# A change to a kernel

A Trainium2 kernel in Tile for eight cores. Each change is traced through the code before it is run; then its result is given, and at the end why.

## The inputs

From the reference program:

~~~python
D_MODEL = 1024
BATCH = 1
SEQ = 128
DEPTH = 1
DEC_BATCH = 1
DEC_SEQ = 512
PAST_LEN = 128
GRID_W = 64
N_FOURIER_GROUPS = 4
FOURIER_GROUP_W = 128
D_FOURIER = N_FOURIER_GROUPS * FOURIER_GROUP_W
N_HEADS = 4
DK_HEAD = 128
DV_HEAD = 256
DK_TOT = N_HEADS * DK_HEAD
DV_TOT = N_HEADS * DV_HEAD
GATE_RANK = 16
GATE_TEMP = 16.0
CHUNK = 32
D_FF = 2816
N_MOD = 9
RMS_EPS = 1e-6
POS_BASE = 10000.0
IN_COLS = D_FOURIER + 2 * DK_TOT + 2 * DV_TOT + 2 * GATE_RANK + 2 * D_MODEL
kernel_name = "hybrid_fnet_gla_macaron_dit_step"
_drawn_inputs = setup_float32
def setup_float32(seed: int = 0) -> dict:
    key = jax.random.key(0)
    ks = jax.random.split(key, 32)
    L, D = DEPTH, D_MODEL
    def nrm(k, shape, scale):
        return jax.random.normal(k, shape, jnp.float32) * scale
    def gain(k, shape):
        return 1.0 + 0.02 * jax.random.normal(k, shape, jnp.float32)
    st_shape = (DEC_BATCH, L, N_HEADS, DK_HEAD, DV_HEAD)
    return {
        "x_prompt": nrm(ks[0], (BATCH, SEQ, D), 1.0),
        "x_sample": nrm(ks[1], (DEC_BATCH, DEC_SEQ, D), 1.0),
        "state_gla_fwd": nrm(ks[2], st_shape, 1.0),
        "state_gla_bwd": nrm(ks[3], st_shape, 1.0),
        "c": nrm(ks[4], (DEC_BATCH, D), 1.0),
        "c_ctx": nrm(ks[5], (D,), 1.0),
        "w_ada": nrm(ks[6], (L, D, N_MOD * D), D ** -0.5),
        "b_ada": nrm(ks[7], (L, N_MOD * D), 0.02),
        "norm_ffn1": gain(ks[8], (L, D)),
        "w_ffn1_gate": nrm(ks[9], (L, D, D_FF), D ** -0.5),
        "w_ffn1_up": nrm(ks[10], (L, D, D_FF), D ** -0.5),
        "w_ffn1_down": nrm(ks[11], (L, D_FF, D), D_FF ** -0.5),
        "norm_mix": gain(ks[12], (L, D)),
        "w_in": nrm(ks[13], (L, D, IN_COLS), D ** -0.5),
        "w_alpha_fwd": nrm(ks[14], (L, GATE_RANK, DK_TOT), GATE_RANK ** -0.5),
        "b_alpha_fwd": nrm(ks[15], (L, DK_TOT), 0.1),
        "w_alpha_bwd": nrm(ks[16], (L, GATE_RANK, DK_TOT), GATE_RANK ** -0.5),
        "b_alpha_bwd": nrm(ks[17], (L, DK_TOT), 0.1),
        "gla_norm": gain(ks[18], (L, DV_TOT)),
        "w_proj_fourier": nrm(ks[19], (L, D_FOURIER, D), D_FOURIER ** -0.5),
        "w_proj_gla": nrm(ks[20], (L, DV_TOT, D), DV_TOT ** -0.5),
        "w_out": nrm(ks[21], (L, D, D), D ** -0.5),
        "norm_ffn2": gain(ks[22], (L, D)),
        "w_ffn2_gate": nrm(ks[23], (L, D, D_FF), D ** -0.5),
        "w_ffn2_up": nrm(ks[24], (L, D, D_FF), D ** -0.5),
        "w_ffn2_down": nrm(ks[25], (L, D_FF, D), D_FF ** -0.5),
        "final_norm": gain(ks[26], (D,)),
    }
def setup_float32(seed=0):
    import zlib
    import numpy as np
    out = dict(_drawn_inputs(seed))
    spreads = {}
    factors = {'state_gla_fwd': 58.955,
     'state_gla_bwd': 49.054,
     'norm_ffn1': 6.811,
     'norm_mix': 3.625,
     'gla_norm': 34.552,
     'norm_ffn2': 20.63,
     'final_norm': 7.837,
     'b_alpha_bwd': 2.691}
    for name, (base, spread) in spreads.items():
        noise = np.random.default_rng([zlib.crc32(name.encode()), seed]).standard_normal(out[name].shape)
        drawn = base * np.exp(spread * noise) if base else spread * noise
        out[name] = __import__('jax').numpy.asarray(drawn.astype(out[name].dtype))
    for name, factor in factors.items():
        out[name] = (out[name] * factor).astype(out[name].dtype)
    return out
def setup_inputs():
    return {k: jnp.asarray(v).astype(jnp.bfloat16) for k, v in setup_float32(0).items()}
~~~

## The kernel

This version passes the check below.

~~~python
import numpy as np
import ml_dtypes
from concourse import mybir
import concourse.bass as bass
ALL8 = ("core_a", "core_b", "hbm")
BF = mybir.dt.bfloat16
F32 = mybir.dt.float32
A = mybir.AluOpType
AF = mybir.ActivationFunctionType
RG = [list(range(8))]
D = 1024
NT = 640
EPS = 1e-6
S1 = (0, 256)
S2 = (256, 256)
PR = (512, 128)
def input_shard_spec():
    return {
        "c": (None, ALL8),
        "c_ctx": (ALL8,),
        "w_ada": (None, ALL8, None),
        "x_prompt": (None, None, ALL8),
        "x_sample": (None, None, ALL8),
        "norm_ffn1": (None, ALL8),
        "norm_mix": (None, ALL8),
        "norm_ffn2": (None, ALL8),
        "final_norm": (ALL8,),
        "gla_norm": (None, ALL8),
        "w_ffn1_gate": (None, None, ALL8),
        "w_ffn1_up": (None, None, ALL8),
        "w_ffn1_down": (None, ALL8, None),
        "w_ffn2_gate": (None, None, ALL8),
        "w_ffn2_up": (None, None, ALL8),
        "w_ffn2_down": (None, ALL8, None),
        "w_proj_fourier": (None, None, ALL8),
        "w_proj_gla": (None, None, ALL8),
        "w_out": (None, ALL8, None),
    }
def _consts():
    bf = ml_dtypes.bfloat16
    c = {}
    t = np.arange(512)
    n_freq = D // 4
    omega = (10000.0 ** (-np.arange(n_freq, dtype=np.float64) / n_freq))
    ra = (t // 64)[:, None] * omega
    ca = (t % 64)[:, None] * omega
    pos = np.concatenate([np.sin(ra), np.cos(ra), np.sin(ca), np.cos(ca)], axis=-1)
    c["pos"] = np.ascontiguousarray(pos.T.reshape(8, 128, 512)).astype(np.float32)
    c["ident"] = np.eye(128).astype(bf)
    w = np.arange(128)
    dw = np.zeros((2, 128, 128))
    for half in range(2):
        wo = half * 64 + np.arange(64)
        ang = 2 * np.pi * np.outer(w, wo) / 128
        dw[half, :, 0:64] = np.cos(ang)
        dw[half, :, 64:128] = -np.sin(ang)
    c["dftw"] = dw.astype(bf)
    ang = 2 * np.pi * (np.outer(t, t) % 512) / 512
    ds = np.stack([np.cos(ang), np.sin(ang)]) / 256.0
    c["dfts"] = np.ascontiguousarray(ds.reshape(2, 4, 128, 512).transpose(2, 0, 1, 3)).astype(bf)
    ang = 2 * np.pi * (np.outer(w, w) % 128) / 128
    dp = np.stack([np.cos(ang), np.sin(ang)]) / 128.0
    c["dftp"] = np.ascontiguousarray(dp.transpose(1, 0, 2)).astype(bf)
    j = np.arange(128)[:, None]
    i = np.arange(128)[None, :]
    M = np.zeros((128, 2, 514))
    le = (j <= i).astype(float)
    ge = (j >= i).astype(float)
    ref = np.where(i < 64, 31, 95)
    M[:, 0, 0:128] = le - (j <= ref)
    M[:, 0, 128:256] = le
    M[:, 0, 256:384] = (j <= 95) - le
    M[:, 0, 384:448] = (j <= 31) - le[:, 0:64]
    M[:, 0, 512] = (j[:, 0] > 95)
    M[:, 0, 513] = 1
    ref = np.where(i < 64, 32, 96)
    M[:, 1, 0:128] = ge - (j >= ref)
    M[:, 1, 128:256] = ge
    M[:, 1, 256:384] = (j >= 32) - ge
    M[:, 1, 448:512] = (j >= 96) - ge[:, 64:128]
    M[:, 1, 512] = (j[:, 0] < 32)
    M[:, 1, 513] = 1
    c["cum"] = (M / 16.0).astype(bf)
    mk = np.zeros((128, 2, 2, 128), np.uint16)
    mk[:, :, 0, :] = (j <= i)[:, None, :]
    mk[:, :, 1, :] = (j >= i)[:, None, :]
    c["mask"] = mk
    sel = np.zeros((8, 128, 8))
    for p in range(8):
        sel[p, :, (p // 2) * 2:(p // 2) * 2 + 2] = 1
    c["sel"] = sel.astype(np.float32)
    return c
def kernel(tc, ins, outs):
    nc = tc.nc
    from contextlib import ExitStack
    es = ExitStack()
    ET = mybir.EngineType
    es.enter_context(tc.manual_schedule(engines={ET.PE, ET.Activation, ET.Pool, ET.SP}))
    C = {k: nc.inline_tensor(v, name="c_" + k) for k, v in _consts().items()}
    c2 = es.enter_context(tc.sbuf_pool(name="cp", bufs=1)).tile([2, 128], BF, name="c2")
    nc.scalar.preload_act_table(AF.Silu)
    nc.sync.dma_start(out=c2[0:1, :], in_=ins["c"][0:1, :])
    nc.sync.dma_start(out=c2[1:2, :], in_=ins["c_ctx"][:].rearrange("(o d) -> o d", o=1))
    pid = nc.sync.partition_id()
    pd = nc.sync.snap(pid * 128, min_val=0, max_val=896)
    hd = nc.sync.snap((pid // 2) * 128, min_val=0, max_val=384)
    hv = nc.sync.snap((pid % 2) * 128, min_val=0, max_val=128)
    hidx = nc.sync.snap(pid // 2, min_val=0, max_val=3)
    par = nc.sync.snap(pid % 2, min_val=0, max_val=1)
    sb = es.enter_context(tc.sbuf_pool(name="sb", bufs=1))
    wk = es.enter_context(tc.sbuf_pool(name="wk", bufs=2))
    dgp = es.enter_context(tc.sbuf_pool(name="dgp", bufs=5))
    pp = es.enter_context(tc.tile_pool(name="pp", bufs=8, space=bass.MemoryType.PSUM))
    def T(shape, dt, name):
        return sb.tile(shape, dt, name=name)
    def ps():
        return pp.tile([128, 512], F32, name="ps", tag="ps")
    def psb():
        return pp.tile([128, 1024], BF, name="psb", tag="ps")
    mm = nc.tensor.matmul
    V = nc.vector
    ACT = nc.scalar.activation
    X = mybir.AxisListType.X
    pend = []
    def ld(t, out, in_, window=None):
        if window is not None:
            while len(pend) > window:
                nc.sync.keepalive_nop([nc.sync.lower_ap(pend.pop(0))])
        nc.sync.dma_start(out=out, in_=in_)
        pend.append(out)
    lda = nc.scalar.dma_start
    ident = T([128, 128], BF, "ident")
    xin = T([128, 5, 128], BF, "xin")
    vrows = T([14, 128], BF, "vrows")
    og = T([128, NT], F32, "og")
    posT = og[:, 0:512]
    wada = T([128, 9, 1024], BF, "wada")
    wada_v = ins["w_ada"][0].rearrange("p (m c) -> p m c", c=1024)
    wg = T([128, 8, 384], BF, "wg")
    wu = T([128, 8, 384], BF, "wu")
    wd = T([128, 3, 1024], BF, "wd")
    nc.gpsimd.memset(wg[:, :, 352:384], 0.0)
    nc.gpsimd.memset(wu[:, :, 352:384], 0.0)
    nc.gpsimd.memset(wd[96:128, 2, :], 0.0)
    lda(out=xin[:, 0:4, :], in_=ins["x_sample"][0].rearrange("(t p) d -> p t d", p=128))
    lda(out=ident[:], in_=C["ident"][:, :])
    lda(out=xin[:, 4, :], in_=ins["x_prompt"][0])
    ld(og, posT, C["pos"][bass.ds(pid, 1), :, :].rearrange("o p t -> (o p) t"))
    ld(wada, wada[:, 0:2, :], wada_v[:, 0:2, :])
    def ld_vecs():
        ld(vrows, vrows[0:9, :], ins["b_ada"][0, :].rearrange("(m c) -> m c", c=1024)[:, bass.ds(pd, 128)])
        for n, k in enumerate(("norm_ffn1", "norm_mix", "norm_ffn2", "gla_norm")):
            ld(vrows, vrows[9 + n:10 + n, :], ins[k][0:1, :])
        ld(vrows, vrows[13:14, :], ins["final_norm"][:].rearrange("(o d) -> o d", o=1))
    def ld_gu(t, k, **kw):
        ld(t, t[:, :, 0:352], ins[k][0].rearrange("(k p) f -> p k f", p=128), **kw)
    def ld_down(k, **kw):
        ld(wd, wd[:, 0:2, :], ins[k][0, 0:256, :].rearrange("(k p) d -> p k d", p=128), **kw)
        ld(wd, wd[0:96, 2, :], ins[k][0, 256:352, :], **kw)
    win_v = ins["w_in"][0].rearrange("(k p) c -> p k c", p=128)
    wf = T([128, 8, 128], BF, "wf")
    dftw = T([128, 128], BF, "dftw")
    wtok = T([128, 8, 288], BF, "wtok")
    wdm = T([128, 8, 5, 128], BF, "wdm")
    wal = T([33, 256], BF, "wal")
    nc.gpsimd.memset(wal[:], 0.0)
    cum = T([128, 2, 514], BF, "cum")
    mask = T([128, 2, 2, 128], mybir.dt.uint16, "mask")
    dftp = T([128, 2, 128], BF, "dftp")
    s0 = T([128, 2, 128], BF, "s0")
    dfts = T([128, 2, 4, 512], BF, "dfts")
    sel = T([128, 8], F32, "sel")
    wpf = T([64, 8, 128], BF, "wpf")
    wpg = T([128, 8, 128], BF, "wpg")
    wo = T([128, 1024], BF, "wo")
    W = dict(window=2)
    ld_gu(wg, "w_ffn1_gate")
    ld_vecs()
    def gate(t):
        nc.gpsimd.memset(t, 0.0)
    def rest_loads():
        ld(wada, wada[:, 2:5, :], wada_v[:, 2:5, :], **W)
        ld(wf, wf[:], win_v[:, :, bass.ds(hd, 128)], **W)
        ld(dftw, dftw[:], C["dftw"][bass.ds(par, 1), :, :].rearrange("o p t -> (o p) t"), **W)
        ld(wtok, wtok[:, :, 0:128], win_v[:, :, bass.ds(pd + 1536, 128)], **W)
        ld(wtok, wtok[:, :, 256:288], win_v[:, :, 3584:3616], **W)
        def ld_dm(n, off):
            ld(wdm, wdm[:, :, n, :], win_v[:, :, bass.ds(off, 128)], **W)
        ld_dm(0, hd + 512)
        ld_dm(1, hd + 1024)
        ld(wal, wal[0:16, 0:128], ins["w_alpha_fwd"][0, :, bass.ds(hd, 128)], **W)
        ld(wal, wal[16:32, 128:256], ins["w_alpha_bwd"][0, :, bass.ds(hd, 128)], **W)
        ld(wal, wal[32:33, 0:128], ins["b_alpha_fwd"][:, bass.ds(hd, 128)], **W)
        ld(wal, wal[32:33, 128:256], ins["b_alpha_bwd"][:, bass.ds(hd, 128)], **W)
        ld_dm(2, pd + 2560)
        ld_dm(3, pd + 3616)
        ld_dm(4, pd + 4640)
        ld(cum, cum[:], C["cum"][:, :, :], **W)
        ld(mask, mask[:], C["mask"][:, :, :, :], **W)
        ld(dftp, dftp[:], C["dftp"][:, :, :], **W)
        ld(sel, sel[:], C["sel"][bass.ds(pid, 1), :, :].rearrange("o p t -> (o p) t"), **W)
        for n, k in enumerate(("state_gla_fwd", "state_gla_bwd")):
            ld(s0, s0[:, n, :], ins[k][0, 0, bass.ds(hidx, 1), :, bass.ds(hv, 128)].rearrange("o p v -> (o p) v"), **W)
        ld(wada, wada[:, 5:9, :], wada_v[:, 5:9, :], **W)
        ld(wpf, wpf[:], ins["w_proj_fourier"][0].rearrange("(r p) c -> p r c", p=64), **W)
        ld(wpg, wpg[:], ins["w_proj_gla"][0].rearrange("(r p) c -> p r c", p=128), **W)
        ld(wo, wo[:], ins["w_out"][0], **W)
        ld(dfts, dfts[:], C["dfts"][:, :, :, :], **W)
    hT = T([128, 8, NT], BF, "hT")
    a2 = T([128, 8, NT], BF, "a2")
    oR = T([128, 8, NT], BF, "oR")
    mR = T([64, 8, NT], BF, "mR")
    stR = T([128, 8, 2, 128], BF, "stR")
    ssR = T([128, 4, 8, 5], F32, "ssR")
    modR = T([128, 8, 9, 2], F32, "modR")
    shR = T([128, 8, 2], BF, "shR")
    ones = T([128, 128], BF, "ones")
    V.memset(ones[:], 1.0)
    mean = T([128, 2], BF, "mean")
    V.memset(mean[:, 0:1], 1.0 / D)
    V.memset(mean[:, 1:2], 1.0 / 256)
    mhalf = T([128, 5], F32, "mhalf")
    nc.gpsimd.memset(mhalf[:], -0.5)
    shared = [t[:] for t in (hT, a2, oR, mR, stR, ssR, modR, shR)]
    cc = es.enter_context(tc.collective(replica_groups=RG, shared_outs=shared, sems=48))
    sems = list(cc.sems)
    def xch(out, in_, **kw):
        s = sems.pop(0)
        inc = cc.remote_dma_broadcast_einops(out, in_, remote_sem=s, **kw)
        cc.wait_inc(s, inc, acquire=[out])
    def gather(out, in_):
        xch(out, in_, repeat="R p f -> S p R f")
    def alltoall(out, in_):
        xch(out, in_, rearrange="R p (S) f -> S p (R) f")
    sc4 = T([128, 2, 2], BF, "sc4")
    vT = T([128, 14], F32, "vT")
    mods = T([128, 9, 2], F32, "mods")
    gsc = T([128, 3, 2], F32, "gsc")
    gts = T([128, 3, 2], F32, "gts")
    modS = T([128, 8, 9, 2], F32, "modS")
    def cond():
        pt = psb()
        nc.tensor.transpose(pt[:, 0:2], c2[:], ident[0:2, 0:2])
        scf = T([128, 2], F32, "scf")
        ACT(scf[:], pt[:, 0:2], AF.Silu)
        V.tensor_copy(sc4[:, :, 0], scf[:])
        V.tensor_tensor(sc4[:, :, 1], scf[:], sc4[:, :, 0], A.subtract)
    def vecs():
        pt = psb()
        nc.tensor.transpose(pt[:, 0:14], vrows[:], ident[0:14, 0:14])
        V.tensor_copy(vT[:], pt[:, 0:14])
    def ada(m0, m1):
        p = ps()
        n = m1 - m0
        for m in range(m0, m1):
            for r in range(8):
                o = ((m - m0) * 8 + r) * 4
                mm(p[:, o:o + 4], wada[:, m, r * 128:(r + 1) * 128], sc4[:].rearrange("p s h -> p (s h)"), start=True, stop=True)
        V.tensor_reduce(modS[:, :, m0:m1, :].rearrange("p r m s -> p m r s"),
                        p[:, 0:n * 32].rearrange("p (m r s h) -> p m r s h", m=n, r=8, s=2), X, A.add)
        alltoall(modR[:, :, m0:m1, :].rearrange("p r m s -> p r (m s)"), modS[:, :, m0:m1, :].rearrange("p r m s -> p r (m s)"))
    def ada_recv(m0, m1):
        n = m1 - m0
        V.tensor_reduce(mods[:, m0:m1, :], modR[:, :, m0:m1, :].rearrange("p r m s -> p m s r"), X, A.add)
        V.tensor_tensor(mods[:, m0:m1, :], mods[:, m0:m1, :], vT[:, m0:m1].unsqueeze(2).to_broadcast([128, n, 2]), A.add)
    def mk_gsc(n):
        V.tensor_scalar(gsc[:, n, :], mods[:, 3 * n + 1, :], 1.0, vT[:, 9 + n:10 + n], A.add, A.mult)
    xT = T([128, NT], F32, "xT")
    hs = T([128, NT], BF, "hs")
    ssl = T([128, 4, 5], F32, "ssl")
    rstd = T([128, 4, 5], F32, "rstd")
    def ssq_cols(p, sq, nt, head):
        for t in range(nt):
            mm(p[:, t:t + 1], sq[:, t * 128:(t + 1) * 128], mean[:, head:head + 1], start=True, stop=True)
    def square(src, w):
        sq = wk.tile([128, 512], BF, name="sq")
        ACT(sq[:, 0:w], src, AF.Square)
        return sq
    def ssq_send(slot, sq, p0, w, head=0):
        t0, nt = p0 // 128, w // 128
        p = ps()
        ssq_cols(p, sq, nt, head)
        V.tensor_scalar(ssl[:, slot, t0:t0 + nt], p[:, 0:nt], EPS / (2 if head else 8), None, A.add)
        gather(ssR[:, slot, :, t0:t0 + nt], ssl[:, slot, t0:t0 + nt])
    def rstd_pre(slot, p0, w, head=False):
        t0, nt = p0 // 128, w // 128
        src = ssR[:, slot, :, t0:t0 + nt]
        if head:
            V.tensor_tensor(src, src, sel[:].unsqueeze(2).to_broadcast([128, 8, nt]), A.mult)
        r = rstd[:, slot, t0:t0 + nt]
        V.tensor_reduce(r, src.rearrange("p r t -> p t r"), X, A.add)
        nc.gpsimd.tensor_tensor(r, r, mhalf[:, 0:nt], A.pow)
        dgs = []
        for t in range(nt):
            dg = dgp.tile([128, 128], BF, name="dg")
            V.tensor_scalar(dg[:], ident[:], rstd[:, slot, t0 + t:t0 + t + 1], None, A.mult)
            dgs.append(dg)
        return dgs
    def rstd_bc(dgs):
        pb = ps()
        for t, dg in enumerate(dgs):
            mm(pb[:, t * 128:(t + 1) * 128], ones[:], dg[:], start=True, stop=True)
        return pb
    def st_of(p0):
        return 1 if p0 >= 512 else 0
    def h_send(n, p0, w, pb):
        st = st_of(p0)
        xr = wk.tile([128, 256], F32, name="xr")
        V.tensor_tensor(xr[:, 0:w], xT[:, p0:p0 + w], pb[:, 0:w], A.mult)
        V.tensor_scalar(hs[:, p0:p0 + w], xr[:, 0:w], gsc[:, n, st:st + 1], mods[:, 3 * n, st:st + 1], A.mult, A.add)
        gather(hT[:, :, p0:p0 + w], hs[:, p0:p0 + w])
    def sum_resid(n, p0, w):
        p = ps()
        for r in range(8):
            mm(p[:, 0:w], ident[:], a2[:, r, p0:p0 + w], start=(r == 0), stop=(r == 7))
        st = st_of(p0)
        V.scalar_tensor_tensor(xT[:, p0:p0 + w], p[:, 0:w], gts[:, n, st:st + 1], xT[:, p0:p0 + w], A.mult, A.add)
    part = T([128, 8, NT], BF, "part")
    hid = T([128, 3, NT], BF, "hid")
    def proj(p, o, wt, f, p0, w):
        for k in range(8):
            mm(p[:, o:o + w], wt[:, k, f * 128:(f + 1) * 128], hT[:, k, p0:p0 + w], start=(k == 0), stop=(k == 7))
    def gu(p0, w, rb=None, bt=None):
        st = st_of(p0)
        groups = [(0, 1), (2,)] if w == 256 else [(0, 1, 2)]
        for fs in groups:
            n = len(fs)
            f0 = fs[0]
            pg = ps()
            for i, f in enumerate(fs):
                proj(pg, i * w, wg, f, p0, w)
            gv = pg[:, 0:n * w].rearrange("p (f w) -> p f w", f=n)
            if n == 1:
                pu, uo = pg, w
            else:
                pu, uo = None, 0
                sgt = None
            sg = wk.tile([128, 512], BF, name="sg")
            sv = sg[:, 0:n * w].rearrange("p (f w) -> p f w", f=n)
            def act_gate():
                if rb is None:
                    ACT(sv, gv, AF.Silu)
                else:
                    tg = wk.tile([128, 512], BF, name="tg")
                    tv = tg[:, 0:n * w].rearrange("p (f w) -> p f w", f=n)
                    V.tensor_tensor(tv, gv, rb.unsqueeze(1).to_broadcast([128, n, w]), A.mult)
                    for i, f in enumerate(fs):
                        ACT(sv[:, i, :], tv[:, i, :], AF.Silu, bias=bt[:, f, 0, st:st + 1])
            if n > 1:
                act_gate()
                yield
                pu = ps()
            for i, f in enumerate(fs):
                proj(pu, uo + i * w, wu, f, p0, w)
            if n == 1:
                act_gate()
            uv = pu[:, uo:uo + n * w].rearrange("p (f w) -> p f w", f=n)
            hv_ = hid[:, f0:f0 + n, p0:p0 + w]
            if rb is None:
                V.tensor_tensor(hv_, uv, sv, A.mult)
            else:
                tu = wk.tile([128, 512], BF, name="tu")
                tv2 = tu[:, 0:n * w].rearrange("p (f w) -> p f w", f=n)
                V.tensor_tensor(tv2, uv, rb.unsqueeze(1).to_broadcast([128, n, w]), A.mult)
                for i, f in enumerate(fs):
                    V.scalar_tensor_tensor(hv_[:, i, :], tv2[:, i, :], bt[:, f, 1, st:st + 1], sv[:, i, :], A.add, A.mult)
            yield
    def evac(n, out, in_):
        if n % 2:
            nc.scalar.copy(out, in_)
        else:
            V.tensor_copy(out, in_)
    def down(p0, w):
        g = 512 // w
        for b in range(8 // g):
            p = ps()
            for i in range(g):
                d = b * g + i
                for f in range(3):
                    mm(p[:, i * w:(i + 1) * w], wd[:, f, d * 128:(d + 1) * 128], hid[:, f, p0:p0 + w], start=(f == 0), stop=(f == 2))
            evac(b, part[:, b * g:(b + 1) * g, p0:p0 + w], p[:].rearrange("p (d w) -> p d w", d=g))
            yield
        alltoall(a2[:, :, p0:p0 + w], part[:, :, p0:p0 + w])
    def run(gen, n=None):
        if n is None:
            for _ in gen:
                pass
        else:
            for _ in range(n):
                next(gen, None)
    sr = T([128, NT], BF, "sr")
    rg = T([128, 3, NT], BF, "rg")
    ega, egb = rg[:, 1, :], rg[:, 2, :]
    QK = T([128, 5, 2, 128], BF, "QK")
    tok = T([128, 5, 288], BF, "tok")
    def fold():
        wfT = T([128, 8, 128], BF, "wfT")
        pf = psb()
        for k in range(8):
            nc.tensor.transpose(pf[:, k * 128:(k + 1) * 128], wf[:, k, :], ident[:])
        V.tensor_copy(wfT[:].rearrange("p a b -> p (a b)"), pf[:])
        yield
        for g in range(2):
            p = ps()
            for k in range(4):
                mm(p[:, k * 128:(k + 1) * 128], wfT[:, g * 4 + k, :], dftw[:], start=True, stop=True)
            nc.scalar.copy(wtok[:, g * 4:g * 4 + 4, 128:256], p[:].rearrange("p (a b) -> p a b", a=4))
    def mix_tok(t):
        p = ps()
        for k in range(8):
            mm(p[:, 0:288], hT[:, k, t * 128:(t + 1) * 128], wtok[:, k, :], start=(k == 0), stop=(k == 7))
        nc.scalar.copy(tok[:, t, :], p[:, 0:288])
    def dmaj(p, n, p0, w):
        for k in range(8):
            mm(p[:, 0:w], wdm[:, k, n, :], hT[:, k, p0:p0 + w], start=(k == 0), stop=(k == 7))
    def mix_qk(p0, w):
        t0, nt = p0 // 128, w // 128
        p = ps()
        dmaj(p, 0, p0, w)
        V.tensor_scalar(QK[:, t0:t0 + nt, 0, :], p[:, 0:w].rearrange("p (t i) -> p t i", i=128), 128.0 ** -0.5, None, A.mult)
        p = ps()
        dmaj(p, 1, p0, w)
        V.tensor_copy(QK[:, t0:t0 + nt, 1, :], p[:, 0:w].rearrange("p (t i) -> p t i", i=128))
    def gate_act(p0, w, src):
        ACT(sr[:, p0:p0 + w], src[0], AF.Silu)
        ACT(ega[:, p0:p0 + w], src[1], AF.Tanh, scale=0.5)
        ACT(egb[:, p0:p0 + w], src[2], AF.Tanh, scale=0.5)
    def mix_rg(p0, w, direct):
        for n in range(3):
            p = ps()
            dmaj(p, 2 + n, p0, w)
            if direct:
                dst = sr[:, p0:p0 + w] if n == 0 else rg[:, n, p0:p0 + w]
                ACT(dst, p[:, 0:w], AF.Tanh if n else AF.Silu, scale=0.5 if n else 1.0)
            else:
                nc.scalar.copy(rg[:, n, p0:p0 + w], p[:, 0:w])
            yield
    aT = T([33, NT], BF, "aT")
    nc.gpsimd.memset(aT[32:33, :], 1.0)
    la = T([128, 5, 256], BF, "la")
    def mix_a(p0, w):
        pa = psb()
        for t in range(w // 128):
            nc.tensor.transpose(pa[0:32, t * 128:(t + 1) * 128], tok[:, p0 // 128 + t, 256:288], ident[:])
        V.tensor_copy(aT[0:32, p0:p0 + w], pa[0:32, 0:w])
    def mix_la(t):
        p = ps()
        mm(p[:, 0:256], aT[:, t * 128:(t + 1) * 128], wal[:], start=True, stop=True)
        ab = wk.tile([128, 256], F32, name="ab")
        ACT(ab[:], p[:, 0:256], AF.Abs)
        ACT(ab[:], ab[:], AF.Exp, scale=-1.0)
        ACT(ab[:], ab[:], AF.Ln, bias=1.0)
        V.scalar_tensor_tensor(la[:, t, :], p[:, 0:256], 0.0, ab[:], A.min, A.subtract)
    mS = T([64, NT], BF, "mS")
    def dft_p():
        p = ps()
        for cs in range(2):
            mm(p[0:64, 0:128], tok[:, 4, 128 + 64 * cs:192 + 64 * cs], dftp[:, cs, :], start=(cs == 0), stop=(cs == 1))
        V.tensor_copy(mS[:, 512:640], p[0:64, 0:128])
        gather(mR[:, :, 512:640], mS[:, 512:640])
    def dft_s():
        p = ps()
        for cs in range(2):
            for k in range(4):
                mm(p[0:64, :], tok[:, k, 128 + 64 * cs:192 + 64 * cs], dfts[:, cs, k, :], start=(cs == 0 and k == 0), stop=(cs == 1 and k == 3))
        V.tensor_copy(mS[:, 0:512], p[0:64, :])
        gather(mR[:, :, 0:512], mS[:, 0:512])
    esc = T([128, 5, 2, 2], F32, "esc")
    E = T([128, 5, 2, 512], BF, "E")
    S = T([128, 5, 2, 128], BF, "S")
    nc.gpsimd.memset(S[:], 0.0)
    kT = T([128, 5, 2, 128], BF, "kT")
    BIG = 3.0e37
    dS = {}
    def skip(t, dr):
        return (dr == 0 and t == 3) or (dr == 1 and t == 0)
    def gla_cum(t):
        p = ps()
        for dr in range(2):
            mm(p[:, 2 * dr:2 * dr + 2], la[:, t, dr * 128:(dr + 1) * 128], cum[:, dr, 512:514], start=True, stop=True)
        pe = p
        for dr in range(2):
            p = ps()
            mm(p[:], la[:, t, dr * 128:(dr + 1) * 128], cum[:, dr, 0:512], start=True, stop=True)
            ACT(E[:, t, dr, :], p[:], AF.Exp)
        ACT(esc[:, t].rearrange("p b c -> p (b c)"), pe[:, 0:4], AF.Exp)
        for c, clamp, x in ((256, True, 1), (384, True, 1), (0, True, 0), (128, False, 0)):
            e = E[:, t, :, c:c + 128]
            m = QK[:, t, x, :].unsqueeze(1).to_broadcast([128, 2, 128])
            if clamp:
                V.scalar_tensor_tensor(e, e, BIG, m, A.min, A.mult)
            else:
                V.tensor_tensor(e, e, m, A.mult)
    def gla_scores(t):
        pk = psb()
        for dr in range(2):
            if not skip(t, dr):
                nc.tensor.transpose(pk[:, dr * 128:(dr + 1) * 128], E[:, t, dr, 256:384], ident[:])
        d0, d1 = (1 if skip(t, 0) else 0), (1 if skip(t, 1) else 2)
        nc.scalar.copy(kT[:, t, d0:d1, :].rearrange("p a b -> p (a b)"), pk[:, d0 * 128:d1 * 128])
        p = ps()
        for dr in range(2):
            iF, iH = (64, 0) if dr == 0 else (0, 64)
            for o, i0 in ((256, iF), (384, iH)):
                mm(p[:, dr * 128 + i0:dr * 128 + i0 + 64], E[:, t, dr, o:o + 128], E[:, t, dr, i0:i0 + 64], start=True, stop=True)
        V.copy_predicated(S[:, t, :, :].rearrange("p a b -> p (a b)"), mask[:, 0, :, :].rearrange("p a b -> p (a b)"), p[:, 0:256])
    def gla_dS(t):
        p = ps()
        for dr in range(2):
            if skip(t, dr):
                continue
            mm(p[:, dr * 128:(dr + 1) * 128], kT[:, t, dr, :], tok[:, t, 0:128], start=True, stop=True)
            d = T([128, 128], BF if t == 4 else F32, f"dS{t}_{dr}")
            V.tensor_scalar(d[:], p[:, dr * 128:(dr + 1) * 128], esc[:, t, dr, 0:1], None, A.mult)
            dS[t, dr] = d
    st = {}
    stb = {(0, 0): s0[:, 0, :], (3, 1): s0[:, 1, :]}
    def gla_step(a, b, dr):
        cur = stb[a, dr] if (a, dr) in ((0, 0), (3, 1)) else st[a, dr]
        nx = T([128, 128], F32, f"st{b}_{dr}")
        V.scalar_tensor_tensor(nx[:], cur, esc[:, a, dr, 1:2], dS[a, dr][:], A.mult, A.add)
        nb = T([128, 128], BF, f"stb{b}_{dr}")
        nc.scalar.copy(nb[:], nx[:])
        st[b, dr] = nx[:]
        stb[b, dr] = nb[:]
    def gla_out(ts):
        p = ps()
        for i, t in enumerate(ts):
            mms = [(tok[:, t, 0:128], S[:, t, 0, :]), (tok[:, t, 0:128], S[:, t, 1, :])]
            if t < 4:
                mms += [(stb[t, 0], E[:, t, 0, 128:256]), (stb[t, 1], E[:, t, 1, 128:256])]
            for n, (l, r) in enumerate(mms):
                mm(p[:, i * 128:(i + 1) * 128], l, r, start=(n == 0), stop=(n == len(mms) - 1))
        p0, w = ts[0] * 128, len(ts) * 128
        sq = square(p[:, 0:w], w)
        V.scalar_tensor_tensor(og[:, p0:p0 + w], p[:, 0:w], vT[:, 12:13], sr[:, p0:p0 + w], A.mult, A.mult)
        return sq
    oS = T([128, NT], BF, "oS")
    def o_send(p0, w, pb):
        V.tensor_tensor(oS[:, p0:p0 + w], og[:, p0:p0 + w], pb[:, 0:w], A.mult)
        gather(oR[:, :, p0:p0 + w], oS[:, p0:p0 + w])
    u = T([128, NT], BF, "u")
    ua = T([128, NT], BF, "ua")
    def branch_a(p0, w):
        p = ps()
        for r in range(8):
            mm(p[:, 0:w], wpf[:, r, :], mR[:, r, p0:p0 + w], start=(r == 0), stop=(r == 7))
        V.scalar_tensor_tensor(ua[:, p0:p0 + w], ega[:, p0:p0 + w], 1.0, p[:, 0:w], A.add, A.mult)
    def branch_b(p0, w):
        p = ps()
        for r in range(8):
            mm(p[:, 0:w], wpg[:, r, :], oR[:, r, p0:p0 + w], start=(r == 0), stop=(r == 7))
        ub = wk.tile([128, 256], BF, name="ub")
        V.scalar_tensor_tensor(ub[:, 0:w], egb[:, p0:p0 + w], 1.0, p[:, 0:w], A.add, A.mult)
        V.tensor_tensor(u[:, p0:p0 + w], ua[:, p0:p0 + w], ub[:, 0:w], A.add)
    def merge(p0, w):
        g = 512 // w
        for b in range(8 // g):
            p = ps()
            for i in range(g):
                d = b * g + i
                mm(p[:, i * w:(i + 1) * w], wo[:, d * 128:(d + 1) * 128], u[:, p0:p0 + w], start=True, stop=True)
            evac(b, part[:, b * g:(b + 1) * g, p0:p0 + w], p[:].rearrange("p (d w) -> p d w", d=g))
        alltoall(a2[:, :, p0:p0 + w], part[:, :, p0:p0 + w])
    rbS = T([128, NT], F32, "rbS")
    def x_send(p0, w):
        s_ = st_of(p0)
        V.tensor_scalar(hs[:, p0:p0 + w], xT[:, p0:p0 + w], gsc[:, 2, s_:s_ + 1], None, A.mult)
        gather(hT[:, :, p0:p0 + w], hs[:, p0:p0 + w])
    def rb_recv(p0, w, pb):
        V.tensor_copy(rbS[:, p0:p0 + w], pb[:, 0:w])
    bt = T([128, 3, 2, 2], F32, "bt")
    shS = T([128, 2], BF, "shS")
    def sh_send():
        V.tensor_copy(shS[:], mods[:, 6, :])
        gather(shR[:], shS[:])
    def sh_proj():
        p = ps()
        for f in range(3):
            for n, wt in enumerate((wg, wu)):
                o = (f * 2 + n) * 2
                for k in range(8):
                    mm(p[:, o:o + 2], wt[:, k, f * 128:(f + 1) * 128], shR[:, k, :], start=(k == 0), stop=(k == 7))
        V.tensor_copy(bt[:].rearrange("p f n s -> p (f n s)"), p[:, 0:12])
    yS = T([128, 5, 128], BF, "yS")
    yR = oR[:].rearrange("p r f -> p (r f)").rearrange("p (t r f) -> p t r f", t=5, r=8)
    def final_out(p0, w, pb):
        yT = wk.tile([128, 256], BF, name="yT")
        V.scalar_tensor_tensor(yT[:, 0:w], xT[:, p0:p0 + w], vT[:, 13:14], pb[:, 0:w], A.mult, A.mult)
        t0, nt = p0 // 128, w // 128
        py = psb()
        for t in range(nt):
            nc.tensor.transpose(py[:, t * 128:(t + 1) * 128], yT[:, t * 128:(t + 1) * 128], ident[:])
        nc.scalar.copy(yS[:, t0:t0 + nt, :], py[:, 0:w].rearrange("p (t i) -> p t i", i=128))
        xch(yR[:, t0:t0 + nt, :, :], yS[:, t0:t0 + nt, :], repeat="R p t f -> S p t R f")
        for t in range(t0, t0 + nt):
            dst = outs[1][0, t * 128:(t + 1) * 128, :] if t < 4 else outs[0][0]
            nc.sync.dma_start(out=dst, in_=yR[:, t].rearrange("p r f -> p (r f)"))
    def warm(n):
        for _ in range(n):
            p = ps()
            mm(p[:], ones[:], dummy[:], start=True, stop=True)
    dummy = T([128, 512], BF, "dummy")
    V.memset(dummy[:], 0.0)
    def xsl(q):
        return xT[:, q[0]:q[0] + q[1]]
    warm(4)
    px = psb()
    for t in range(5):
        nc.tensor.transpose(px[:, t * 128:(t + 1) * 128], xin[:, t, :], ident[:])
    V.tensor_tensor(xT[:, 0:512], px[:, 0:512], posT, A.add)
    nc.scalar.copy(xT[:, 512:640], px[:, 512:640])
    cond()
    warm(4)
    sqa = square(xT[:, 0:512], 512)
    sqb = square(xT[:, 512:640], 128)
    p = ps()
    ssq_cols(p, sqa, 4, 0)
    ssq_cols(p[:, 4:5], sqb, 1, 0)
    V.tensor_scalar(ssl[:, 0, :], p[:, 0:5], EPS / 8, None, A.add)
    gather(ssR[:, 0, :, :], ssl[:, 0, :])
    gate(wu[0:1, 0, 0:1])
    ld_gu(wu, "w_ffn1_up")
    ada(0, 2)
    vecs()
    warm(4)
    dgs = rstd_pre(0, 0, 640)
    ada_recv(0, 2)
    mk_gsc(0)
    pbP = rstd_bc(dgs[4:])
    pbS = rstd_bc(dgs[:4])
    h_send(0, *PR, pbP)
    h_send(0, *S1, pbS[:, 0:256])
    gate(wd[0:1, 0, 0:1])
    ld_down("w_ffn1_down")
    h_send(0, *S2, pbS[:, 256:512])
    gate(wada[0:1, 2, 0:1])
    rest_loads()
    warm(5)
    g0 = gu(*PR)
    run(g0)
    g1 = gu(*S1)
    run(g1, 1)
    run(down(*PR))
    ada(2, 5)
    run(g1, 1)
    ada_recv(2, 5)
    V.tensor_scalar(gts[:, 0, :], mods[:, 2, :], 0.5, None, A.mult)
    mk_gsc(1)
    run(g1)
    sum_resid(0, *PR)
    sq = square(xsl(PR), 128)
    g2 = gu(*S2)
    run(g2, 1)
    ssq_send(1, sq, *PR)
    d1 = down(*S1)
    run(d1, 2)
    dgP = rstd_pre(1, *PR)
    run(d1)
    fd = fold()
    run(fd, 1)
    h_send(1, *PR, rstd_bc(dgP))
    run(g2, 1)
    run(fd)
    run(g2)
    sum_resid(0, *S1)
    sq = square(xsl(S1), 256)
    mix_tok(4)
    mix_qk(*PR)
    ssq_send(1, sq, *S1)
    d2 = down(*S2)
    run(d2, 2)
    mix_a(*PR)
    dg1 = rstd_pre(1, *S1)
    run(d2)
    h_send(1, *S1, rstd_bc(dg1))
    run(mix_rg(*PR, True))
    nc.scalar.preload_act_table_set("natural_log_exp_and_others")
    mix_la(4)
    ada(5, 9)
    dft_p()
    gla_cum(4)
    mix_tok(0)
    sum_resid(0, *S2)
    sq = square(xsl(S2), 256)
    ada_recv(5, 9)
    V.tensor_scalar(gts[:, 1, :], mods[:, 5, :], 0.5, None, A.mult)
    V.tensor_scalar(gts[:, 2, :], mods[:, 8, :], 0.5, None, A.mult)
    mk_gsc(2)
    mix_tok(1)
    ssq_send(1, sq, *S2)
    sh_send()
    gla_scores(4)
    mix_a(*S1)
    mix_qk(*S1)
    dg2 = rstd_pre(1, *S2)
    gla_dS(4)
    sqP = gla_out([4])
    mix_la(0)
    mix_la(1)
    rg1 = mix_rg(*S1, False)
    run(rg1, 1)
    ssq_send(3, sqP, *PR, head=1)
    h_send(1, *S2, rstd_bc(dg2))
    gate(wg[0:1, 0, 0:1])
    ld_gu(wg, "w_ffn2_gate", **W)
    ld_gu(wu, "w_ffn2_up", **W)
    ld_down("w_ffn2_down", **W)
    gather(stR[:, :, 0, :], dS[4, 0][:])
    gather(stR[:, :, 1, :], dS[4, 1][:])
    run(rg1, 1)
    gla_cum(0)
    dgP = rstd_pre(3, *PR, head=True)
    gla_cum(1)
    o_send(*PR, rstd_bc(dgP))
    run(rg1)
    gla_scores(0)
    branch_a(*PR)
    mix_tok(3)
    gla_dS(0)
    gla_scores(1)
    branch_b(*PR)
    mix_tok(2)
    gla_dS(1)
    merge(*PR)
    mix_a(*S2)
    gla_step(0, 1, 0)
    gla_step(1, 2, 0)
    mix_qk(*S2)
    mix_la(3)
    mix_la(2)
    dft_s()
    gla_cum(3)
    sum_resid(1, *PR)
    x_send(*PR)
    sq = square(xsl(PR), 128)
    rg2 = mix_rg(*S2, False)
    run(rg2, 1)
    gla_cum(2)
    ssq_send(2, sq, *PR)
    gla_scores(3)
    run(rg2, 1)
    gla_dS(3)
    dgP = rstd_pre(2, *PR)
    gla_scores(2)
    gla_step(3, 2, 1)
    run(rg2)
    gla_dS(2)
    ACT(sr[:, 0:512], rg[:, 0, 0:512], AF.Silu)
    gla_step(2, 1, 1)
    gla_step(1, 0, 1)
    gla_step(2, 3, 0)
    rb_recv(*PR, rstd_bc(dgP))
    sqa = gla_out([2, 3])
    sqb = gla_out([0, 1])
    ACT(ega[:, 0:512], ega[:, 0:512], AF.Tanh, scale=0.5)
    ACT(egb[:, 0:512], egb[:, 0:512], AF.Tanh, scale=0.5)
    branch_a(0, 512)
    ssq_send(3, sqa, *S2, head=1)
    ssq_send(3, sqb, *S1, head=1)
    sh_proj()
    dga = rstd_pre(3, *S2, head=True)
    dgb = rstd_pre(3, *S1, head=True)
    fg = gu(*PR, rb=rbS[:, 512:640], bt=bt)
    run(fg, 1)
    o_send(*S2, rstd_bc(dga))
    o_send(*S1, rstd_bc(dgb))
    run(fg)
    branch_b(*S2)
    run(down(*PR))
    merge(*S2)
    branch_b(*S1)
    warm(4)
    merge(*S1)
    for dr in range(2):
        o = outs[2 + dr][0, 0].rearrange("h p (x v) -> p h x v", x=2)
        for x in range(2):
            nc.sync.dma_start(out=o[:, :, x, :], in_=stR[:].rearrange("p (h x) a b -> p h x a b", x=2)[:, :, x, dr, :])
    sum_resid(2, *PR)
    sqP = square(xsl(PR), 128)
    sum_resid(1, *S2)
    x_send(*S2)
    sq2 = square(xsl(S2), 256)
    ssq_send(0, sqP, *PR)
    warm(3)
    ssq_send(2, sq2, *S2)
    sum_resid(1, *S1)
    x_send(*S1)
    sq1 = square(xsl(S1), 256)
    warm(3)
    dg2 = rstd_pre(2, *S2)
    dgP = rstd_pre(0, *PR)
    ssq_send(2, sq1, *S1)
    warm(4)
    rb_recv(*S2, rstd_bc(dg2))
    g2 = gu(*S2, rb=rbS[:, 256:512], bt=bt)
    run(g2, 1)
    dg1 = rstd_pre(2, *S1)
    pbP = rstd_bc(dgP)
    run(g2, 1)
    rb_recv(*S1, rstd_bc(dg1))
    run(g2)
    g1 = gu(*S1, rb=rbS[:, 0:256], bt=bt)
    run(g1, 1)
    final_out(*PR, pbP)
    run(down(*S2))
    run(g1)
    sum_resid(2, *S2)
    sq2 = square(xsl(S2), 256)
    warm(3)
    ssq_send(0, sq2, *S2)
    d1 = down(*S1)
    run(d1, 2)
    dg2 = rstd_pre(0, *S2)
    run(d1)
    final_out(*S2, rstd_bc(dg2))
    warm(10)
    sum_resid(2, *S1)
    sq1 = square(xsl(S1), 256)
    warm(4)
    ssq_send(0, sq1, *S1)
    dg1 = rstd_pre(0, *S1)
    warm(10)
    final_out(*S1, rstd_bc(dg1))
    es.close()
~~~

## The check

Each version is built for the chip and then run in the instruction-level simulator with its race detector on. The run must end, and the outputs must be finite and agree with the reference within bounds. A version can fail by a data race, a semaphore race, a deadlock, NaN or inf, wrong values, a read of memory that it has not written, or a refusal by the build. The simulator fills memory that was never written with NaN and refuses most reads of bytes that still belong to an earlier tile. Tile gives a tile its slot at its first write; tiles of one tag take their slots in the order in which the code first writes them, while other ready work may be reordered; a deadlock over slots is found when the kernel is built. The race detector takes semaphore waits and drains, with what follows from them, as order. Queue order serves between TensorE's matmuls and transposes, except in the row-tile case below; on another engine it does not order a compute instruction's write after an earlier compute instruction's read, whatever the distance. It also counts as data races, when nothing orders them, two engines on one PSUM bank and 32-partition quadrant, reads included; two matmuls from different row tiles of one tiling mode into one bank and quadrant; and two Pool instructions in which different Q7 cores both read or both write the same 16 partitions, the cores being counted from each operand's start partition. A wait on an engine's compute instruction covers its earlier compute instructions. Most reads of SBUF or PSUM bytes last written under another tensor's name are refused, padding included.

## Change 1, to the kernel above

~~~diff
--- before.py
+++ after.py
@@ -178,6 +178,9 @@
     ld_vecs()
     def gate(t):
         nc.gpsimd.memset(t, 0.0)
+    def ld_dfts():
+        for i in range(2):
+            ld(dfts, dfts[:, i], C["dfts"][:, i], **W)
     def rest_loads():
         ld(wada, wada[:, 2:5, :], wada_v[:, 2:5, :], **W)
         ld(wf, wf[:], win_v[:, :, bass.ds(hd, 128)], **W)
@@ -205,7 +208,6 @@
         ld(wpf, wpf[:], ins["w_proj_fourier"][0].rearrange("(r p) c -> p r c", p=64), **W)
         ld(wpg, wpg[:], ins["w_proj_gla"][0].rearrange("(r p) c -> p r c", p=128), **W)
         ld(wo, wo[:], ins["w_out"][0], **W)
-        ld(dfts, dfts[:], C["dfts"][:, :, :, :], **W)
     hT = T([128, 8, NT], BF, "hT")
     a2 = T([128, 8, NT], BF, "a2")
     oR = T([128, 8, NT], BF, "oR")
@@ -666,8 +668,8 @@
     sum_resid(0, *S1)
     sq = square(xsl(S1), 256)
     mix_tok(4)
+    ssq_send(1, sq, *S1)
     mix_qk(*PR)
-    ssq_send(1, sq, *S1)
     d2 = down(*S2)
     run(d2, 2)
     mix_a(*PR)
@@ -679,147 +681,160 @@
     mix_la(4)
     ada(5, 9)
     dft_p()
-    gla_cum(4)
-    mix_tok(0)
     sum_resid(0, *S2)
     sq = square(xsl(S2), 256)
+    mix_tok(0)
+    ssq_send(1, sq, *S2)
+    mix_tok(1)
+    gla_cum(4)
+    mix_a(*S1)
+    dg2 = rstd_pre(1, *S2)
+    mix_qk(*S1)
+    mix_la(0)
+    mix_la(1)
+    gla_scores(4)
+    h_send(1, *S2, rstd_bc(dg2))
+    gate(dfts[0:1, 0, 0, 0:1])
+    ld_dfts()
+    ld_gu(wg, "w_ffn2_gate", **W)
+    ld_gu(wu, "w_ffn2_up", **W)
+    ld_down("w_ffn2_down", **W)
+    gla_dS(4)
+    rg1 = mix_rg(*S1, False)
+    run(rg1, 1)
+    sqP = gla_out([4])
+    gla_cum(0)
+    run(rg1, 1)
+    ssq_send(3, sqP, *PR, head=1)
+    gather(stR[:, :, 0, :], dS[4, 0][:])
+    gather(stR[:, :, 1, :], dS[4, 1][:])
+    gla_cum(1)
+    run(rg1)
+    gla_scores(0)
+    mix_tok(3)
+    dgP = rstd_pre(3, *PR, head=True)
+    gla_dS(0)
+    mix_tok(2)
+    gla_scores(1)
+    mix_a(*S2)
+    o_send(*PR, rstd_bc(dgP))
+    mix_qk(*S2)
+    gla_dS(1)
     ada_recv(5, 9)
     V.tensor_scalar(gts[:, 1, :], mods[:, 5, :], 0.5, None, A.mult)
     V.tensor_scalar(gts[:, 2, :], mods[:, 8, :], 0.5, None, A.mult)
     mk_gsc(2)
-    mix_tok(1)
-    ssq_send(1, sq, *S2)
     sh_send()
-    gla_scores(4)
-    mix_a(*S1)
-    mix_qk(*S1)
-    dg2 = rstd_pre(1, *S2)
-    gla_dS(4)
-    sqP = gla_out([4])
-    mix_la(0)
-    mix_la(1)
-    rg1 = mix_rg(*S1, False)
-    run(rg1, 1)
-    ssq_send(3, sqP, *PR, head=1)
-    h_send(1, *S2, rstd_bc(dg2))
-    gate(wg[0:1, 0, 0:1])
-    ld_gu(wg, "w_ffn2_gate", **W)
-    ld_gu(wu, "w_ffn2_up", **W)
-    ld_down("w_ffn2_down", **W)
-    gather(stR[:, :, 0, :], dS[4, 0][:])
-    gather(stR[:, :, 1, :], dS[4, 1][:])
-    run(rg1, 1)
-    gla_cum(0)
-    dgP = rstd_pre(3, *PR, head=True)
-    gla_cum(1)
-    o_send(*PR, rstd_bc(dgP))
-    run(rg1)
-    gla_scores(0)
-    branch_a(*PR)
-    mix_tok(3)
-    gla_dS(0)
-    gla_scores(1)
-    branch_b(*PR)
-    mix_tok(2)
-    gla_dS(1)
-    merge(*PR)
-    mix_a(*S2)
+    mix_la(3)
+    mix_la(2)
     gla_step(0, 1, 0)
     gla_step(1, 2, 0)
-    mix_qk(*S2)
-    mix_la(3)
-    mix_la(2)
+    branch_a(*PR)
+    branch_b(*PR)
     dft_s()
     gla_cum(3)
-    sum_resid(1, *PR)
-    x_send(*PR)
-    sq = square(xsl(PR), 128)
+    merge(*PR)
+    gla_cum(2)
     rg2 = mix_rg(*S2, False)
     run(rg2, 1)
-    gla_cum(2)
-    ssq_send(2, sq, *PR)
     gla_scores(3)
     run(rg2, 1)
     gla_dS(3)
-    dgP = rstd_pre(2, *PR)
     gla_scores(2)
+    sum_resid(1, *PR)
     gla_step(3, 2, 1)
     run(rg2)
     gla_dS(2)
+    x_send(*PR)
     ACT(sr[:, 0:512], rg[:, 0, 0:512], AF.Silu)
     gla_step(2, 1, 1)
     gla_step(1, 0, 1)
     gla_step(2, 3, 0)
-    rb_recv(*PR, rstd_bc(dgP))
     sqa = gla_out([2, 3])
     sqb = gla_out([0, 1])
+    sqP = square(xsl(PR), 128)
+    sh_proj()
+    p = ps()
+    ssq_cols(p, sqb, 2, 1)
+    ssq_cols(p[:, 2:4], sqa, 2, 1)
+    V.tensor_scalar(ssl[:, 3, 0:4], p[:, 0:4], EPS / 2, None, A.add)
+    gather(ssR[:, 3, :, 0:4], ssl[:, 3, 0:4])
     ACT(ega[:, 0:512], ega[:, 0:512], AF.Tanh, scale=0.5)
     ACT(egb[:, 0:512], egb[:, 0:512], AF.Tanh, scale=0.5)
+    ssq_send(2, sqP, *PR)
     branch_a(0, 512)
-    ssq_send(3, sqa, *S2, head=1)
-    ssq_send(3, sqb, *S1, head=1)
-    sh_proj()
-    dga = rstd_pre(3, *S2, head=True)
-    dgb = rstd_pre(3, *S1, head=True)
+    dgs = rstd_pre(3, 0, 512, head=True)
+    warm(3)
+    pbS = rstd_bc(dgs)
+    o_send(*S2, pbS[:, 256:512])
+    o_send(*S1, pbS[:, 0:256])
+    dgP = rstd_pre(2, *PR)
+    warm(2)
+    rb_recv(*PR, rstd_bc(dgP))
     fg = gu(*PR, rb=rbS[:, 512:640], bt=bt)
-    run(fg, 1)
-    o_send(*S2, rstd_bc(dga))
-    o_send(*S1, rstd_bc(dgb))
     run(fg)
     branch_b(*S2)
+    branch_b(*S1)
+    merge(*S2)
+    merge(*S1)
     run(down(*PR))
-    merge(*S2)
-    branch_b(*S1)
-    warm(4)
-    merge(*S1)
     for dr in range(2):
         o = outs[2 + dr][0, 0].rearrange("h p (x v) -> p h x v", x=2)
         for x in range(2):
             nc.sync.dma_start(out=o[:, :, x, :], in_=stR[:].rearrange("p (h x) a b -> p h x a b", x=2)[:, :, x, dr, :])
-    sum_resid(2, *PR)
-    sqP = square(xsl(PR), 128)
     sum_resid(1, *S2)
     x_send(*S2)
     sq2 = square(xsl(S2), 256)
-    ssq_send(0, sqP, *PR)
     warm(3)
     ssq_send(2, sq2, *S2)
     sum_resid(1, *S1)
     x_send(*S1)
     sq1 = square(xsl(S1), 256)
-    warm(3)
+    warm(2)
     dg2 = rstd_pre(2, *S2)
-    dgP = rstd_pre(0, *PR)
     ssq_send(2, sq1, *S1)
-    warm(4)
+    warm(2)
     rb_recv(*S2, rstd_bc(dg2))
     g2 = gu(*S2, rb=rbS[:, 256:512], bt=bt)
     run(g2, 1)
     dg1 = rstd_pre(2, *S1)
-    pbP = rstd_bc(dgP)
     run(g2, 1)
     rb_recv(*S1, rstd_bc(dg1))
     run(g2)
-    g1 = gu(*S1, rb=rbS[:, 0:256], bt=bt)
+    sum_resid(2, *PR)
+    sqP = square(xsl(PR), 128)
+    T1, T0 = (128, 128), (0, 128)
+    g1 = gu(*T1, rb=rbS[:, 128:256], bt=bt)
     run(g1, 1)
-    final_out(*PR, pbP)
-    run(down(*S2))
+    ssq_send(0, sqP, *PR)
+    d2 = down(*S2)
+    run(d2, 2)
+    dgP = rstd_pre(0, *PR)
+    run(d2)
     run(g1)
+    final_out(*PR, rstd_bc(dgP))
+    g0 = gu(*T0, rb=rbS[:, 0:128], bt=bt)
+    run(g0, 1)
     sum_resid(2, *S2)
     sq2 = square(xsl(S2), 256)
+    run(down(*T1))
+    ssq_send(0, sq2, *S2)
+    run(g0)
+    dg2 = rstd_pre(0, *S2)
     warm(3)
-    ssq_send(0, sq2, *S2)
-    d1 = down(*S1)
-    run(d1, 2)
-    dg2 = rstd_pre(0, *S2)
-    run(d1)
+    run(down(*T0))
     final_out(*S2, rstd_bc(dg2))
-    warm(10)
-    sum_resid(2, *S1)
-    sq1 = square(xsl(S1), 256)
+    sum_resid(2, *T1)
+    sq1 = square(xsl(T1), 128)
     warm(4)
-    ssq_send(0, sq1, *S1)
-    dg1 = rstd_pre(0, *S1)
-    warm(10)
-    final_out(*S1, rstd_bc(dg1))
+    ssq_send(0, sq1, *T1)
+    sum_resid(2, *T0)
+    sq0 = square(xsl(T0), 128)
+    warm(3)
+    ssq_send(0, sq0, *T0)
+    dg1 = rstd_pre(0, *T1)
+    final_out(*T1, rstd_bc(dg1))
+    dg0 = rstd_pre(0, *T0)
+    warm(4)
+    final_out(*T0, rstd_bc(dg0))
     es.close()
~~~

### Trace

**1. Hunks.**
- `ld_dfts` replaces the `dfts` load in `rest_loads` with two window-2 loads, behind `gate(dfts[0:1, 0, 0, 0:1])`. The gate on `wg` goes.
- `ssq_send(1, sq, *S1)` moves above `mix_qk(*PR)`.
- The middle section is reordered: slot 1 S2 exchange, `mix_*`, `gla_*`, `ada_recv(5, 9)`, `sh_send`, `branch_*`, `merge(*PR)`.
- Head statistics for S1 and S2 become one gather, `ssR[:, 3, :, 0:4]`. `sqa`, `sqb` and `sqP` (tag `sq`, `bufs=2`) are created in a row.
- The second `down(*PR)` follows both merges. S1's last FFN is split into `T1=(128,128)` and `T0=(0,128)`: `hid`, `a2`, `ssR` slot 0, `yS`, `yR`.

**2. dfts.** C["dfts"] is [128,2,4,512]; `dfts[:, i]` and `C["dfts"][:, i]` are both [128,4,512] for i=0 and 1, so both halves are filled. The gate writes one element at partition 0, and the DMA of i=0 overwrites it under the same tile name. `dft_s` reads `dfts[:, cs, k, :]`, far below `ld_dfts()`. Does the lost `wg` gate leave the `wg` load unordered against ffn1's matmuls? The DMA writes tile `wg`, so Tile orders it behind the readers in `gu(*S2)`; the gate only delayed the load. `wd` is likewise last read by `down(*S2)`, which is earlier in code.

**3. Exchange count.** `sems=48`, one popped per exchange. Counting:
- slot 0, `ada(0,2)`, three `h_send(0)`: 5.
- `down(PR)`, `ada(2,5)`, slot 1 PR, `down(S1)`, `h_send` PR: 10.
- slot 1 S1, `down(S2)`, `h_send` S1, `ada(5,9)`, `dft_p`: 15.
- slot 1 S2, `h_send` S2, slot 3 PR, two `stR`: 20.
- `o_send` PR, `sh_send`, `dft_s`, `merge` PR, `x_send` PR: 25.
- slot 3 joint, slot 2 PR, `o_send` S2 and S1, `merge` S2: 30.
- `merge` S1, `down(PR)`, `x_send` S2, slot 2 S2, `x_send` S1: 35.
- slot 2 S1, slot 0 PR, `down(S2)`, `final_out` PR, `down(T1)`: 40.
- slot 0 S2, `down(T0)`, `final_out` S2, slot 0 T1, slot 0 T0: 45.
- `final_out` T1 and T0: 47.

The list does not run dry, and no semaphore is used twice.

**4. Middle dataflow.** `mix_tok(0)` and `mix_tok(1)` precede `mix_a(*S1)`, which precedes `mix_la(0)` and `mix_la(1)`; `mix_qk(*S1)` precedes `gla_cum(0)`. `gla_cum(4)` has `QK[:,4]` and `la[:,4]`. For S2, `mix_tok(3)`, `mix_tok(2)`, `mix_a(*S2)`, `mix_qk(*S2)`, `mix_la(3)`, `mix_la(2)` come before `gla_cum(3)` and `gla_cum(2)`. `h_send(1, *S2)` comes before the first of these. `gla_step(1, 2, 0)` needs `dS[1, 0]`, made by `gla_dS(1)`, and `st[1, 0]` from the step before. `gla_step(3, 2, 1)` follows `gla_dS(3)`, and `gla_step(2, 1, 1)` follows `gla_dS(2)`.

Late `ada_recv(5, 9)`: `gts[:, 1]` is first read in `sum_resid(1, *PR)`, `gsc[:, 2]` in `x_send(*PR)`, `mods[:, 6]` in `sh_send`; all follow. The raw `rg[:, 0, 0:512]` is complete after `run(rg2)`, before the Silu into `sr` that `gla_out([2, 3])` reads.

**5. Three `sq` tiles on two slots.** `sqa = gla_out([2, 3])` takes one slot, `sqb = gla_out([0, 1])` the other, then `sqP = square(xsl(PR), 128)` needs a slot while both are still to be read, `sqb` by `ssq_cols(p, sqb, 2, 1)` and after it `sqa` by `ssq_cols(p[:, 2:4], sqa, 2, 1)`. ScalarE is in the manual order, so its queue stops at `sqP`. Is that a cycle? PE must reach the `sqb` matmuls without any ScalarE work after `sqP`. From `gla_out` through these PE has only `sh_proj`, with operands `wg`, `wu` and `shR`, and the `sqb` columns. PSUM slots for those two `ps` tiles are free at the latest once the tiles eight writes back and all before them are released; the readers of the two eight back (`nc.scalar.copy` in `rg2`, the squares in `gla_out`, VectorE ops) all stand before `sqP`, and those of older tiles too. `wg` and `wu` come from SP, and `shR` from a gather sent earlier. So PE reads `sqb`, its slot is released, and `sqP` is written; its reader `ssq_send(2, sqP, *PR)` comes later on PE. That closes unless the builder demanded one joint order for all manual engines; the printed lines only name engines, `manual_schedule(engines={...})`, so that remains a residual risk.

**6. Joint head statistics.** `ssq_cols(p, sqb, 2, 1)` fills columns 0–1 (tokens 0–255), `p[:, 2:4]` takes `sqa`, tokens 256–511. `gla_out([2, 3])` does put chunk 2 at column 0. `EPS / 2` matches head=1. `rstd_pre(3, 0, 512, head=True)`: nt=4, `mhalf[:, 0:4]`, four `dg` tiles of five. `pbS[:, 256:512]` goes to S2 and `pbS[:, 0:256]` to S1. All four `dg` are read by `rstd_bc` before the code writes the single tile of `rstd_pre(2, *PR)`.

**7. Split S1 tail.** With w=128, `gu` uses groups `[(0, 1, 2)]`, 384 columns in a bank. `run(g1, 1)` does the gate half; `run(g1)` the up half, with one `sg` live in between. `st_of(128)=0`; `rbS[:, 128:256]` was written by `rb_recv(*S1)`. `down(*T1)`: g=4, two banks of 4×128 columns, then `a2[:, :, 128:256]`. T0 covers 0–127. `rstd_pre(0, *T1)` has t0=1, nt=1; `final_out` writes `yS[:, 1:2]` and output rows 128–255. The last trip, T0, covers rows 0–127, so all 640 rows are stored.

At the end `sq2`, `sq1` and `sq0` rotate: `sq1` is created after `ssq_send(0, sq2)`, and `sq0` after `ssq_send(0, sq1)`.

**8. Remote overwrites.** Could a core send into bytes a peer still reads?
- `a2` PR: the second `down(*PR)` needs `hT` PR from every peer, and a peer's `x_send(*PR)` depends on its `sum_resid(1, *PR)`.
- `hT` PR: `x_send(*PR)` waits for every peer's `merge(*PR)`, whose PE work follows that peer's `mix_rg(*PR)`. The S2 and S1 cases follow their merges in the same way.
- `a2` T1 and T0: their down sends need `hT` S1 from each peer, sent after that peer's `sum_resid(1, *S1)`.
- `yR` aliases `oR`: `final_out(*PR)` waits on slot 0 PR statistics, whose PE columns on each peer come after `branch_b(*S1)`. The Trainium skill says that matmuls complete in program order, so that read is over.
- `ssR` slot 0 columns are reused long after `rstd_pre(0, 0, 640)`, behind many exchanges that depend on it.

**9. PE waits on exchanges.** Does any core's PE wait on data whose sender sits later on another PE? `merge(*PR)` needs `branch_b(*PR)`, needing `o_send(*PR)`, which is earlier. `sum_resid(2, *PR)` follows `run(down(*PR))`. `sum_resid(2, *S2)` follows `run(d2)`; `sum_resid(2, *T1)` follows `run(down(*T1))`, and T0 likewise. Each send stands above its receive in identical code on all cores.

**10. Weighing.** No changed line yields a wrong index, an unordered overwrite or an exhausted count. The riskiest new access is the `sqP` write into `sqb`'s slot, closed by `ssq_cols(p, sqb, 2, 1)` needing nothing later on ScalarE. If the forecast fails, a build deadlock there ranks first. The forecast is a pass.

Verdict before the run: it passes the check (chance of passing: 77 in 100).

### Result

The version passed the check.

## Why change 1 passed

A near version read memory that it had not written, or went out of bounds:

~~~text
concourse.bass_interp.WorkerFailure: Worker process crashed during simulation: 2 (exit code 1), 4 (exit code 1), 5 (exit code 1), 6 (exit code 1), 8 (exit code 1)
Worker 2 raised RuntimeError: Attempt to read data for sbuf tensor gts_177 (id: 44) accessed memory that's uninitialized
(The other workers' errors are in this exception's `raised`, and on stderr.)
~~~

From that version to this one:

~~~diff
--- before.py
+++ after.py
@@ -721,4 +721,9 @@
     mix_qk(*S2)
     gla_dS(1)
+    ada_recv(5, 9)
+    V.tensor_scalar(gts[:, 1, :], mods[:, 5, :], 0.5, None, A.mult)
+    V.tensor_scalar(gts[:, 2, :], mods[:, 8, :], 0.5, None, A.mult)
+    mk_gsc(2)
+    sh_send()
     mix_la(3)
     mix_la(2)
@@ -746,9 +751,4 @@
     gla_step(1, 0, 1)
     gla_step(2, 3, 0)
-    ada_recv(5, 9)
-    V.tensor_scalar(gts[:, 1, :], mods[:, 5, :], 0.5, None, A.mult)
-    V.tensor_scalar(gts[:, 2, :], mods[:, 8, :], 0.5, None, A.mult)
-    mk_gsc(2)
-    sh_send()
     sqa = gla_out([2, 3])
     sqb = gla_out([0, 1])
~~~

The place most easily broken is the late block `ada_recv(5, 9)` with its two `gts` writes and `mk_gsc(2)`, which change 1 moved down towards its first reader. `sum_resid(1, *PR)` runs `V.scalar_tensor_tensor(xT[:, p0:p0 + w], p[:, 0:w], gts[:, n, st:st + 1], ...)` with n=1 and st=1, so it needs `gts[:, 1, 1:2]`. Before the late block only `gts[:, 0, :]` had been filled, for the first residual. In this version `V.tensor_scalar(gts[:, 1, :], mods[:, 5, :], 0.5, None, A.mult)` stands after `gla_dS(1)` and before `mix_la(3)`, ahead of that read.

The near version has the same block after `gla_step(2, 3, 0)`, while `sum_resid(1, *PR)` stands earlier, before `gla_step(3, 2, 1)`. The message, "sbuf tensor gts_177 ... uninitialized", names that tile; the message gives no line, but `gts` is read only in `sum_resid`, and `sum_resid(1, *PR)` is the only call above the block that reads a slice other than 0. `x_send(*PR)`, which reads `gsc[:, 2, ...]`, also stood above the block; that read is not run as a separate case.

The rule comes from the check and the message: most reads of bytes never written are refused, this one included. Tile orders a read after earlier writes in the code; a writer placed later cannot supply it.

On a chip. No chip run of this version is shown, and a pass in the simulator leaves that open.

The trace in hindsight. Step 4 decided it: it listed `gts[:, 1]`, `gsc[:, 2]` and `mods[:, 6]` with their first readers and found the writers earlier. Step 10 ranked another access, the `sqP` slot, as riskiest; the near run shows the `gts` order was the nearer danger.

Step 5 is partly false: for the two tiles eight back it names "`nc.scalar.copy` in `rg2`, the squares in `gla_out`, VectorE ops". Counted back, `sh_proj` meets `gla_dS(3)`, read by VectorE, and the joint statistics tile meets `pk` of `gla_scores(2)`, read by the `kT` copy, so of the three only "VectorE ops" fits. Both still precede `sqP`, so its conclusion stands.

The 47 exchanges of step 3 recount correctly. Step 5's doubt about a joint order of the manual engines was a guess; the pass settles that this build accepts the order.

To carry over. When a block that fills one slice of a persistent tile is moved later, find the first reader of that very slice through every helper call and check that the write still precedes it; an earlier write to another slice does not count.
